# Two-layer transformer trunk with attention, convolution mixing and gated feed-forwards

A Trainium2 kernel in Tile, and a series of changes to it. Each change is traced through the code, then its result is given.

The kernel streams weight slabs by DMA, splits each into a rounded part `whi` and a remainder `wlo`, and multiplies split activations on PE, with most products arranged as seven block products. In each mixer, `outputs` computes gate pairs and the `co` and `ao` units, while a list `jobs` of deferred work, mostly on DVE and ACT, is popped one entry at each `spot()`. Gates live in `tmp` tiles, which share four slots of tag `t`, or in two `gp` slots of tag `g`. `tc.manual_schedule(engines=ORDERED)` keeps PE, DVE and ACT in code order around this part, and tracked tile accesses order the engines and DMAs against each other. The split results `mo` then feed the products `po`, which are added into `x`.

## The inputs

The reference program's inputs, by name, type and shape:

~~~text
x_prompt: float32 [1, 512, 1024]
x_sample: float32 [8, 16, 1024]
cache_k: float32 [2, 8, 256, 8, 64]
cache_v: float32 [2, 8, 256, 8, 64]
state_conv: float32 [2, 8, 2, 512]
norm_ffn1: float32 [2, 1024]
w_ffn1_gu: float32 [2, 1024, 5632]
w_ffn1_down: float32 [2, 2816, 1024]
norm_mix: float32 [2, 1024]
w_in: float32 [2, 1024, 5120]
b_gate: float32 [2, 2048]
w_conv: float32 [2, 3, 512]
rel_bias: float32 [2, 8, 257]
w_conv_out: float32 [2, 512, 1024]
w_attn_out: float32 [2, 512, 1024]
w_o: float32 [2, 1024, 1024]
norm_ffn2: float32 [2, 1024]
w_ffn2_gu: float32 [2, 1024, 5632]
w_ffn2_down: float32 [2, 2816, 1024]
norm_final: float32 [1024]
~~~

## The kernel

This version passes the check below. Parts that the changes do not touch are left out, as marked.

~~~python
from contextlib import ExitStack
import numpy as np
import concourse.bass as bass
import concourse.tile as tile
from concourse import mybir
from concourse._compat import with_exitstack
from concourse.masks import make_identity
F32 = mybir.dt.float32
F32R = mybir.dt.float32r
AF = mybir.ActivationFunctionType
ALU = mybir.AluOpType
PSUM = bass.MemoryType.PSUM
P = 128
D = 1024
L = 2
SEQ = 512
NB = 8
TS = 16
T = SEQ + NB * TS
HT = T // 2
PAST = 256
H = 8
HD = 64
AW = H * HD
CW = 512
FF = 2816
KT = D // P
FT = FF // P
FH = FT // 2
CT = CW // P
CHUNK = 64
CLIP = 128
CH = 1024
EPS = 1e-6
NEG = -1e30
USEG = 2 + TS
NP = KT // 2
NT = T // P
FFNS = {"a0": ((4, 4, 4, 4, 4, 2), 4), "b0": ((2, 4, 4, 4, 8), 0),
        "a1": ((4, 4, 4, 4, 4, 2), 0), "b1": ((3, 4, 4, 4, 4, 3), 0)}
PARTS = slice(0, 3 * P), slice(3 * P, T)
TURNS = (
# ... lines 43 to 45 left out
ROWS = (1, 2)
XT4, XN6, XT7, X21, X22, X11, XT5 = range(7)
UW = 2 + SEQ + NB * USEG
O_G1, O_GM, O_G2, O_GF = 0, L * KT, 2 * L * KT, 3 * L * KT
O_BG = O_GF + KT
O_WC = O_BG + L * 2 * KT
O_ST = O_WC + L * 3 * CT
NSM = O_ST + L * CT * NB * 2
# ... lines 54 to 59 left out
def by_seven(name, j):
    at, n = chunk_at(name, j)
    return n == 4 and at >= FFNS[name][1] and at + n < FT
# ... lines 63 to 93 left out
    def put(kind):
        out.append((kind, inside[0]))
    def plain(n):
        for kind in [8] * (n // 8) + [n % 8] * (n % 8 > 0):
            put(kind)
# ... lines 99 to 132 left out
def two(ps):
    return ps[:, :, :HT]
def halves(t):
    return t.rearrange("p (a b) -> p a b", a=2)
@with_exitstack
def trunk(ctx: ExitStack, tc: tile.TileContext, xin, wst, small, pbias, samplebias, kcache, vcache,
          yout, ko, vo, co):
    nc = tc.nc
    PE, DVE, ACT, POOL, SP = nc.tensor, nc.vector, nc.scalar, nc.gpsimd, nc.sync
    cp = ctx.enter_context(tc.tile_pool(name="cp", bufs=1))
    xp = ctx.enter_context(tc.tile_pool(name="xp", bufs=1))
    hp = ctx.enter_context(tc.tile_pool(name="hp", bufs=KT))
    wp = ctx.enter_context(tc.tile_pool(name="wp", bufs=3))
    tp = ctx.enter_context(tc.tile_pool(name="tp", bufs=4))
    sp = ctx.enter_context(tc.tile_pool(name="sp", bufs=2))
    ps = ExitStack()
    banks = {}
    def layout(name, pairs):
        ps.close()
        banks.clear()
        for tag, n in (("acc", 2 * pairs), ("pr", 4 - 4 * pairs), ("att", 4)):
            if n:
                banks[tag] = ps.enter_context(
                    tc.tile_pool(name=f"{tag}{name}", bufs=n, space=PSUM, reuse_waits="tile"))
    ORDERED = {mybir.EngineType.PE, mybir.EngineType.DVE, mybir.EngineType.Activation}
    def acc(name):
        return banks["acc"].tile([P, 2, 512], F32, tag="acc", name=name)
    def att(name):
        return banks["att"].tile([P, 512], F32, tag="att", name=name)
    def pr(name):
        return banks["pr"].tile([P, 512], F32, tag="pr", name=name)
    def tmp(name):
        return tp.tile([P, UW], F32, tag="t", name=name)[:, :T]
    def split(hi, lo, src):
        ACT.copy(hi, src)
        DVE.tensor_tensor(out=lo, in0=src, in1=hi.bitcast(F32), op=ALU.subtract)
# ... lines 169 to 179 left out
    def load(i):
        while len(raws) <= i:
            n = len(raws)
            if fourth[n] and n % 4 == 3:
                raw = pool[0].tile([P, CH], F32, tag="raw4", name=f"raw{n}", bufs=1)
            else:
                raw = wp.tile([P, CH], F32, tag="raw", name=f"raw{n}", bufs=3)
# ... lines 187 to 189 left out
    def add(out, a, b):
        DVE.tensor_tensor(out=out, in0=a, in1=b, op=ALU.add)
# ... lines 192 to 194 left out
    def source(i):
        if i >= len(slabs):
            return None
        if i not in sources:
# ... lines 199 to 204 left out
            else:
                rb = load(n + 1)
                if arg == 1 and kind == "gu":
                    st = sums[n] = pool[0].tile([P, CH], F32, tag="s65", name=f"s65_{n}", bufs=1)
# ... lines 209 to 211 left out
                elif arg == 1:
                    flush()
                    st = sums[n] = spool[0].tile([P, CH // 2], F32, tag="s6", name=f"s6_{n}", bufs=1)
# ... lines 215 to 227 left out
    def prep(i):
# ... lines 229 to 232 left out
        hi = wp.tile([P, CH], F32R, tag="whi", name=f"whi{i}", bufs=3)
        lo = wp.tile([P, CH], F32R, tag="wlo", name=f"wlo{i}", bufs=3)
# ... lines 235 to 241 left out
    def flush():
        for lo, src, hi in pending:
            DVE.tensor_tensor(out=lo, in0=src, in1=hi.bitcast(F32), op=ALU.subtract)
        pending.clear()
    used = [0]
    def slab(hold=False):
        flush()
        i = used[0]
        used[0] += 1
        while len(ready) < min(i + 2, len(slabs)):
            prep(len(ready))
            flush()
        prep(i + 2)
        if not hold:
            flush()
        return ready[i], slabs[i]
    def ahead():
        source(len(ready))
    def begin():
        prep(used[0] + 2)
    def quiet():
        used[0] += 1
        return ready[used[0] - 1]
    def chunk():
        return slab()[0]
    hold = [False]
    class Tiles:
        def __init__(self):
            self.cur = None
            self.at = self.n = 0
        def take(self):
            if self.at == self.n:
                self.cur, (kind, _, width) = slab(hold[0])
                assert kind == "plain"
                self.at, self.n = 0, width // P
            j = self.at
            self.at += 1
            return tuple(c[:, j * P : (j + 1) * P] for c in self.cur)
    tiles = Tiles()
    def soon():
        return tc.high_priority(offset=300)
    def multiply(ps, ws, xs, first, last):
        (wh, wl), (xh, xl) = ws, xs
        for j, (w, x) in enumerate(((wh, xh), (wh, xl), (wl, xh))):
            for a in range(2):
                PE.matmul(ps[:, a, :HT], w, x[:, a * HT : (a + 1) * HT],
                          start=first and j == 0, stop=last and j == 2)
# ... lines 289 to 295 left out
    def product(ps, ops, at=()):
        for _ in steps(ps, ops, at):
            pass
    def block(ps, s, half, ops, ks, start, stop):
        for kp in ks:
            w = [z[:, (half * NP + kp) * P : (half * NP + kp + 1) * P] for z in s]
            xh, xl = ops(kp)
            for j, (a, b) in enumerate(((w[0], xh), (w[0], xl), (w[1], xh))):
                PE.matmul(ps, a, b, start=start and kp == 0 and j == 0,
                          stop=stop and kp == NP - 1 and j == 2, skip_group_check=True)
    sm = cp.tile([P, NSM], F32, name="sm")
    ACT.dma_start(sm, small)
    ident = cp.tile([P, P], F32, name="ident")
    make_identity(nc, ident)
    ones = cp.tile([P, P], F32, name="ones")
    POOL.memset(ones, 1.0)
    epst = cp.tile([P, 1], F32, name="epst")
    POOL.memset(epst, EPS)
    early = cp.tile([P, 1], F32, name="early")
    less = cp.tile([P, L * KT], F32, name="less")
    POOL.tensor_scalar(out=less, in0=sm[:, O_GM : O_GM + L * KT], scalar1=-1.0, scalar2=None, op0=ALU.mult)
    xall = xp.tile([P, KT, T], F32, name="x")
    x = [xall[:, k] for k in range(KT)]
    for k in range(KT):
        SP.dma_start(x[k], xin[:, k, :])
        if k == 0:
            raws.append(wp.tile([P, CH], F32, tag="raw", name="raw0", bufs=3))
# ... lines 323 to 325 left out
    def norm(pool, name, goff, ssum):
        out = []
        for k in range(KT):
            g = sm[:, goff + k : goff + k + 1]
            hi = hp.tile([P, T], F32R, tag="hhi", name=f"hhi{name}_{k}")
            lo = hp.tile([P, T], F32R, tag="hlo", name=f"hlo{name}_{k}")
# ... lines 332 to 343 left out
        st.caps = pool.tile([P, T], F32, name=f"caps{name}")
        st.rr = pool.tile([P, T], F32, name=f"rr{name}")
# ... lines 346 to 356 left out
    class Stats:
        def __init__(self, name):
            self.name = name
            self.s = sp.tile([P, NT], F32, tag="nrms", name=f"nrms{name}", bufs=3)
            self.r = sp.tile([P, NT], F32, tag="ninv", name=f"ninv{name}", bufs=2)
# ... lines 362 to 367 left out
        def roots(self):
            ACT.activation(self.s, self.ps[:, :NT], AF.Sqrt, bias=epst[:, 0:1], scale=1.0 / D)
            DVE.reciprocal(self.r, self.s)
# ... lines 371 to 375 left out
    def scaled(out, ps, rr):
        DVE.tensor_tensor(out=halves(out), in0=two(ps), in1=halves(rr), op=ALU.mult)
    class Expand(Stats):
        def __init__(self, fp, name, goff):
            super().__init__(name)
            self.fp, self.goff = fp, goff
            self.ssum = fp.tile([P, T], F32, tag="ssum", name=f"ssum{name}", bufs=1)
            self.rho = fp.tile([P, T], F32, tag="rho", name=f"rho{name}", bufs=1)
            self.ops, self.late = [], []
            self.sq = self.rest = None
            self.known = False
        def final(self, m, square=True):
            kp, odd = divmod(m, 2)
            n = f"{self.name}_{kp}"
            if not odd:
                self.E = self.fp.tile([P, 3, HT], F32, name=f"xe{n}", tag="even", bufs=1)
                hi = self.fp.tile([P, 7, HT], F32R, name=f"xhi{n}", tag=f"xhi{kp}")
                lo = self.fp.tile([P, 7, HT], F32R, name=f"xlo{n}", tag=f"xlo{kp}")
                self.ops.append((hi, lo))
            else:
                O = self.fp.tile([P, 5, HT], F32, name=f"xo{n}", tag="odd", bufs=1)
            E = self.E
# ... lines 398 to 402 left out
            B = O[:, 3:5] if odd else E[:, 0:3:2]
            ACT.activation(B, halves(x[m]), AF.Copy, scale=g)
            if not odd:
                DVE.tensor_tensor(out=E[:, 1], in0=E[:, 0], in1=E[:, 2], op=ALU.subtract)
                self.flush()
                ACT.copy(hi[:, 5:7], E[:, 0:2])
                self.late.append((lo[:, 5:7], E[:, 0:2], hi[:, 5:7]))
            else:
# ... lines 411 to 417 left out
                self.flush()
                def rest():
                    ACT.copy(hi[:, 0:3], O[:, 0:3])
                    self.late.append((lo[:, 0:3], O[:, 0:3], hi[:, 0:3]))
                    if end:
                        self.flush()
                self.rest = rest
                if not end:
                    rest()
            if m == KT - 2:
                self.sq6 = self.sq
            elif not end:
                self.add()
        def flush(self):
            for lo, src, hi in self.late:
                DVE.tensor_tensor(out=lo, in0=src, in1=hi.bitcast(F32), op=ALU.subtract)
            self.late.clear()
# ... lines 435 to 448 left out
        def add(self):
            if self.sq is not None:
                add(self.ssum, self.ssum, self.sq)
            self.sq = None
        def total(self, ps):
            self.sums([self.ssum], ps)
        def root(self):
            ACT.activation(self.s, self.ps[:, :NT], AF.Sqrt, bias=epst[:, 0:1], scale=1.0 / D)
        def diagonal(self):
            DVE.reciprocal(self.r, self.s)
            self.turn(self.ssum, self.r)
# ... lines 460 to 467 left out
    def opening(fp, name, goff, n, put, tails):
# ... lines 469 to 471 left out
        whi, wlo = (wp.tile([P, CH], F32R, tag=f"w{t}", name=f"w{t}0", bufs=3) for t in ("hi", "lo"))
        ready.append((whi, wlo))
        for k in range(KT):
            g = sm[:, goff + k : goff + k + 1]
            hi = hp.tile([P, T], F32R, tag="hhi", name=f"hhi{name}_{k}")
            lo = hp.tile([P, T], F32R, tag="hlo", name=f"hlo{name}_{k}")
# ... lines 478 to 490 left out
        def out(i):
            j, up = divmod(i, 2)
            if not up:
                gs.append(tmp(f"g{name}_{j}"))
                if j:
# ... lines 496 to 500 left out
            u = tmp(f"u{name}_{j}") if j > 1 else fp.tile([P, T], F32, tag="cap", name=f"u{name}_{j}", bufs=5)
# ... lines 502 to 512 left out
        for i in range(2 * n):
# ... lines 514 to 537 left out
            if i == max(made):
                ex.rest()
        ahead()
        begin()
        out(2 * n - 1)
        def parts(j, u):
            hi = hp.tile([P, T], F32R, tag="hhi", name=f"ahi{name}_{j}")
            lo = hp.tile([P, T], F32R, tag="hlo", name=f"alo{name}_{j}")
            split(hi, lo, u)
            put(j, (hi, lo))
        for j in sorted(range(n), key=lambda j: j < 2):
            tails.append(lambda j=j: parts(j, us[j]))
        ex.rest = None
        return ex
    def seven(n, bank, X, c1, u2, c5, first, second, third, last):
        def new(i):
            return bank(f"m{i}{n}")[:, :HT]
        def mul(ps, s, half, x, start):
            for ks in (range(NP // 2), range(NP // 2, NP)):
                block(ps, s, half, x, ks, start, True)
                yield
        def weights():
            with tc.high_priority(offset=150):
                return chunk()
        s, pa = weights(), new("a")
        yield from mul(pa, s, 0, X["11"], True)
        with soon():
            ACT.copy(c1, pa)
        pb = new("b")
        yield from mul(pb, s, 1, X["21"], True)
        with soon():
            first(pb)
        s = weights()
        yield from mul(pa, s, 0, X["N6"], False)
# ... lines 572 to 588 left out
    def gate_up(fp, n, ex, first, tails, put, j, pair, later, at):
        pa, pb, pc = (att(f"p{i}{n}")[:, :HT] for i in "abc")
        def cap(name):
            return fp.tile([P, 2, HT], F32, tag="cap", name=f"{name}{n}", bufs=5)
        def mul(ps, s, half, x, ks, start, stop):
            block(ps, s, half, lambda kp: tuple(z[:, x] for z in ex.ops[kp]), ks, start, stop)
        def spot(name):
            step(later, f"g{at}{name}")
        every, most, end = range(NP), range(NP - 1), range(NP - 1, NP)
        g, u = tmp(f"g{n}"), tmp(f"u{n}")
        t1, t2 = slice(0, HT), slice(HT, T)
        both = cap("c1_")
        c1, u2, c5 = both[:, 0], both[:, 1], cap("c5_")[:, 0]
        rho = ex.rho
        if first:
            new = not ex.known
            s0, s1 = quiet(), quiet()
            mul(pa, s0, 0, X11, every, True, True)
            ACT.copy(c1, pa)
            if ex.rest:
                ex.rest()
            flush()
            if new:
# ... lines 612 to 617 left out
            if new:
                mul(pb, s0, 1, X21, most, True, True)
                mul(pa, s1, 0, XN6, most, False, True)
                mul(pb, s0, 1, X21, end, True, True)
                mul(pa, s1, 0, XN6, end, False, True)
            else:
                mul(pa, s1, 0, XN6, every, False, True)
                mul(pb, s0, 1, X21, every, True, True)
            ACT.copy(u2, pa)
            add(u[:, t1], pb, c1)
            for t in tails[2:]:
                t()
# ... lines 630 to 648 left out
            DVE.tensor_tensor(out=g[:, t2], in0=g[:, t2], in1=rho[:, t2], op=ALU.mult)
            if not new:
                third()
                prep(len(ready))
                flush()
            s3 = slab(True)[0]
        else:
            s0 = quiet()
            mul(pa, s0, 0, X11, every, True, True)
            ACT.copy(c1, pa)
            prep(used[0] + 1)
            spot("e1")
            for t in tails:
                t()
            tails.clear()
            spot("e2")
            flush()
            mul(pb, s0, 1, X21, every, True, True)
            add(u[:, t1], pb, c1)
            s1 = slab(True)[0]
            flush()
            mul(pa, s1, 0, XN6, every, False, True)
            ACT.copy(u2, pa)
            spot("e3")
            mul(pc, s1, 1, XT5, every, True, True)
            ACT.copy(c5, pc)
            s2 = slab(True)[0]
            spot("e4")
            mul(pa, s2, 0, XT7, every, False, True)
            add(g[:, t2], pa, c5)
# ... lines 679 to 685 left out
        mul(pa, s3, 0, XT4, every, False, True)
        DVE.tensor_tensor(out=g[:, t1], in0=pa, in1=rho[:, t1], op=ALU.mult)
        ACT.activation(g, g, AF.Silu, scale=-1.0)
        spot("e7")
        flush()
        def tail(weights=True):
# ... lines 692 to 694 left out
            hi = hp.tile([P, T], F32R, tag="hhi", name=f"ahi{n}")
            lo = hp.tile([P, T], F32R, tag="hlo", name=f"alo{n}")
# ... lines 697 to 706 left out
    class Pair:
        def __init__(self, fp, name, i, later, spots):
            self.fp, self.name, self.i, self.later, self.spots = fp, name, i, later, spots
            self.E, self.X, self.done = None, {}, 0
        def product(self, n, u, g, hi, lo):
            if self.E is None:
                z = self.E = self.fp.tile([P, 3, HT], F32, name=f"de{n}", tag="even", bufs=1)
# ... lines 714 to 716 left out
            else:
                z = self.O = self.fp.tile([P, 5, HT], F32, name=f"do{n}", tag="odd", bufs=1)
                DVE.tensor_tensor(out=z[:, 3:5], in0=halves(u), in1=halves(g), op=ALU.mult)
                at, kinds = slice(3, 5), (X21, X22)
                self.later.append(self)
                self.work = self.rest()
            flush()
            ACT.copy(halves(hi), z[:, at])
            self.low(halves(lo), halves(hi), z[:, at])
            self.keep(kinds, hi, lo)
        def low(self, lo, hi, z):
            DVE.tensor_tensor(out=lo, in0=z, in1=hi.bitcast(F32), op=ALU.subtract)
# ... lines 729 to 732 left out
        def rest(self):
            E, O = self.E, self.O
            for o, a, b in ((XN6, E[:, 1], O[:, 4]), (XT4, O[:, XN6], O[:, 3])):
                DVE.scalar_tensor_tensor(out=O[:, o], in0=a, scalar=-1.0, in1=b,
                                         op0=ALU.mult, op1=ALU.subtract)
            DVE.tensor_tensor(out=O[:, XT7], in0=O[:, 4], in1=E[:, 2], op=ALU.subtract)
            yield
            hi, lo = (hp.tile([P, T], F32R, tag=f"h{i}", name=f"t{i}{self.name}") for i in ("hi", "lo"))
            ACT.copy(halves(hi), O[:, 1:3])
            yield
            self.low(halves(lo), halves(hi), O[:, 1:3])
            self.keep((XN6, XT7), hi, lo)
            yield
            hi, lo = (self.fp.tile([P, HT], F32R, tag=f"t4{i}{self.i}", name=f"t4{i}{self.name}", bufs=1)
                      for i in ("hi", "lo"))
            ACT.copy(hi, O[:, 0])
            yield
            self.low(lo, hi, O[:, 0])
            self.keep((XT4,), hi, lo)
            yield
    def step(later, place):
        for p in later:
            while p.done < 5 and p.spots[p.done] == place:
                next(p.work)
                p.done += 1
    def down_rows(fp, n, ms, pairs, tails, later):
        A, B = (acc(f"d{i}{n}") for i in "ab")
        a, b = ([z[:, u, :HT] for u in range(2)] for z in (A, B))
        c = [att(f"dc{n}_{u}")[:, :HT] for u in range(2)]
        t1, t2 = slice(0, HT), slice(HT, T)
        second = ms[0] > 0
        def mul(ps, s, half, kind, start):
            for u in range(2):
# ... lines 766 to 772 left out
        def place(name):
            step(later, f"r{int(second)}{name}")
# ... lines 775 to 778 left out
        def stage(name, ps, scale=0.5):
            z = fp.tile([P, 2, HT], F32, tag="cap", name=f"{name}{n}", bufs=5)
# ... lines 781 to 786 left out
        def rows(r, cols):
            return xall[:, ms[r] : ms[r] + 3 : 2, cols]
        def send(z, r, cols):
            POOL.dma_start(rows(r, cols), z, accum_op=ALU.add)
        def take(ps, r, cols, scale=0.5):
            xs = rows(r, cols)
            for d, z in ((xs, two(ps)),) if ps in (A, B) else zip((xs[:, 0], xs[:, 1]), ps):
                DVE.scalar_tensor_tensor(out=d, in0=z, scalar=scale, in1=d, op0=ALU.mult, op1=ALU.add)
        s0 = quiet()
        mul(a, s0, 0, X11, True)
        c1 = stage("c1_", A)
        prep(used[0] + 1)
        begin()
        if not second:
            tail()
        flush()
        place("d1")
        mul(b, s0, 1, X21, True)
        take(B, 0, t1)
        send(c1, 0, t1)
        s1 = slab(True)[0]
        flush()
# ... lines 809 to 825 left out
        mul(a, s3, 0, XT4, False)
        take(A, 1, t1, -0.5)
        flush()
    def ffn(name, fp, ex, goff, after, end=False):
# ... lines 830 to 837 left out
        def order(engines):
            mode.close()
            mode.enter_context(tc.manual_schedule(engines=engines))
# ... lines 841 to 843 left out
        for what, a in ffn_order(name):
# ... lines 845 to 850 left out
            if what == "gu":
                pair = None
                if by_seven(name, a):
                    i, odd = divmod(a - chunk_at(name, a)[0], 2)
                    if not odd:
                        at = chunk_at(name, a)[0]
                        rows = at and by_seven(name, at - 1)
# ... lines 858 to 862 left out
            if what == "rows":
                ms, js = a
                down_rows(fp, f"{name}_{js[0]}_{ms[0]}", ms, [pairs[j] for j in js[::2]], tails, later)
                continue
            js = a[0][1]
            if js[0] == last or len(a) * len(js) >= KT:
                for t in tails:
                    t()
                tails.clear()
            if after is not None and js[0] == last:
                nxt = nxt or after()
            if end and js[0] == last:
                nxt.all([act[j] for j in js])
                break
            for m, js in a:
                if js[0] == last and m < 2 and first_two:
                    if m == 0:
                        two_pd = [acc(f"pd{name}_{js[0]}_{i}") for i in range(2)]
                        ws = [[tiles.take() for _ in js] for i in range(2)]
                        for ks in (js[:-1], js[-1:]):
                            for p, w in zip(two_pd, ws):
                                for j in ks:
                                    multiply(p, w[j - js[0]], act[j], j == js[0], j == js[-1])
                    pd = two_pd[m]
# ... lines 887 to 892 left out
                DVE.scalar_tensor_tensor(out=halves(x[m]), in0=two(pd), scalar=0.5,
                                         in1=halves(x[m]), op0=ALU.mult, op1=ALU.add)
                if not done:
                    flush()
                if nxt:
                    nxt.final(m)
        hold[0] = False
        if not nxt:
            flush()
        mode.close()
        return nxt
    def mixer(l, after):
        with tc.tile_pool(name=f"yp{l}", bufs=1, reuse_waits="tile") as yp, \
             tc.tile_pool(name=f"op{l}", bufs=1, reuse_waits="tile") as op:
            yas = yp.tile([P, CT, T], F32, name=f"ya{l}")
            h, st, stats = norm(yp, f"m{l}", O_GM + l * KT, yas[:, 0, :])
            rr = st.rr
            yc = yp.tile([P, CT, T], F32, name=f"yc{l}")
# ... lines 911 to 913 left out
            ops = Operands(l, op, h, ycs, [yas[:, c, :] for c in range(1, CT)])
            t1, t2 = slice(0, HT), slice(HT, T)
            cs = st.caps[:, t1], st.caps[:, t2], op.tile([P, HT], F32, name=f"c5{l}")
            gates = {}
            def sigmoid(g, m, scale=1.0):
                bg = O_BG + l * 2 * KT + m
                ACT.activation(g, g, AF.Sigmoid, bias=sm[:, bg : bg + 1], scale=scale)
            layout(f"a{l}", 0)
            with tc.tile_pool(name=f"mp{l}", bufs=2, reuse_waits="tile") as mp:
                cn = mp.tile([P, CT, 2 * (1 + NB)], F32, name=f"cn{l}", bufs=1)
                rr2 = mp.tile([P, T], F32, name=f"rr2{l}", bufs=1)
                def pair(n, *given):
                    return seven(f"{l}_{n}", pr, ops.X, *cs, *given)
                def upper(u):
                    return lambda pb: add(u[:, t1], pb, cs[0]), lambda pc: add(u[:, t2], pc, cs[1])
                def lower(g, scale=-1.0):
                    def by(c, src):
                        DVE.scalar_tensor_tensor(out=g[:, c], in0=src, scalar=scale, in1=rr[:, c],
                                                 op0=ALU.mult, op1=ALU.mult)
                    def second(pa):
                        add(g[:, t2], pa, cs[2])
                        by(t2, g[:, t2])
                    return second, lambda pa: by(t1, pa)
                def both(n, u, g, third, last, scale=-1.0):
                    (up1, up2), (lo2, lo1) = upper(u), lower(g, scale)
# ... lines 939 to 945 left out
                def gate_pair(m):
                    u, g = gates[m], gates[m + 1] = tmp(f"g{l}_{m}"), tmp(f"g{l}_{m + 1}")
                    def third():
                        DVE.tensor_tensor(out=u, in0=u, in1=rr, op=ALU.mult)
                        sigmoid(u, m)
                    return both(f"g{m}", u, g, third, lambda: sigmoid(g, m + 1))
# ... lines 952 to 960 left out
                        def last():
                            DVE.tensor_tensor(out=ycs[c + 1], in0=ycs[c + 1], in1=g, op=ALU.mult)
# ... lines 963 to 968 left out
            with tc.tile_pool(name=f"gp{l}", bufs=1, reuse_waits="tile") as gp, \
                 tc.manual_schedule(engines=ORDERED):
                hold[0] = True
                mo = outputs(l, gp, ops.X, st, cs, yc, yas, sigmoid, gates)
        ex = after()
        with tc.manual_schedule(engines=ORDERED):
            hold[0] = True
            pos = [acc(f"po{l}_{m}") for m in range(2)]
            ws = [[tiles.take() for _ in mo] for _ in pos]
            for ks in (range(KT // 2), range(KT // 2, KT)):
                for po, w in zip(pos, ws):
                    for k in ks:
                        multiply(po, w[k], mo[k], k == 0, k == KT - 1)
            for m in range(KT):
                if m < 2:
                    po = pos[m]
                else:
                    po = acc(f"po{l}_{m}")
                    product(po, mo)
                ex.weights(m)
                DVE.tensor_tensor(out=halves(x[m]), in0=two(po), in1=halves(x[m]), op=ALU.add)
                if m < KT - 1:
                    flush()
                ex.final(m)
        return ex
    class Operands:
        def __init__(self, l, pool, h, first, second):
            self.l, self.h = l, h
            self.ts = [tuple(pool.tile([P, 3, HT], F32R, name=f"t{i}{l}_{kp}") for i in ("hi", "lo"))
                       for kp in range(NP)]
            self.a = [halves(z) for z in first]
            self.b = [halves(second[kp % len(second)]) for kp in range(NP)]
            t1, t2 = slice(0, HT), slice(HT, T)
            of_h = lambda odd, c: lambda kp: tuple(z[:, c] for z in h[2 * kp + odd])
            made = lambda i: lambda kp: tuple(z[:, i] for z in self.ts[kp])
            self.X = {"11": of_h(0, t1), "T5": of_h(0, t2), "21": of_h(1, t1), "22": of_h(1, t2),
                      "N6": made(0), "T7": made(1), "T4": made(2)}
        def gains(self, kp):
            e, o = (O_GM + self.l * KT + k for k in (2 * kp, 2 * kp + 1))
            return sm[:, e : e + 1], sm[:, o : o + 1], less[:, o - O_GM : o - O_GM + 1]
        def minus(self, out, a, s, b):
            DVE.scalar_tensor_tensor(out=out, in0=a, scalar=s, in1=b, op0=ALU.mult, op1=ALU.subtract)
        def parts(self, hi, lo, z):
            ACT.copy(hi, z)
            DVE.tensor_tensor(out=lo, in0=z, in1=hi.bitcast(F32), op=ALU.subtract)
# ... lines 1014 to 1026 left out
        def t5(self, kp):
            self.parts(*(z[:, HT:] for z in self.h[2 * kp]), self.a[kp][:, 1])
    def outputs(l, gp, X, st, cs, yc, yas, sigmoid, gates):
        rr, t1, t2 = st.rr, slice(0, HT), slice(HT, T)
        spare = gp.tile([P, CT, T], F32, name=f"mm{l}")
        mm = [z[:, i] for z in (yc, spare) for i in range(CT)]
        x11, x21, x22, xN6, xT5, xT7, xT4 = (X[i] for i in ("11", "21", "22", "N6", "T5", "T7", "T4"))
        c1, u2, c5 = cs
        z0 = gp.tile([P, 2, T], F32, name=f"z0{l}")
        z1 = halves(st.caps)
        every = range(NP)
        jobs, mo = [], []
        def spot():
            if jobs:
                jobs.pop(0)()
        def drain():
            while jobs:
                spot()
        def accumulate(out, z):
            POOL.dma_start(out, z, accum_op=ALU.add)
        def times(out, g, scale=1.0):
            DVE.tensor_tensor(out=out, in0=out, in1=g, op=ALU.mult)
        def gate_pair(m):
            n = f"{l}_{m}"
            pa, pb, pc = (att(f"q{i}{n}")[:, :HT] for i in "abc")
            if m % 6 == 4:
                u, g = (gp.tile([P, T], F32, tag="g", name=f"g{n}{i}", bufs=2) for i in "ab")
            else:
                u, g = tmp(f"g{n}"), tmp(f"g{n}_1")
            gates[m], gates[m + 1] = u, g
            s0 = quiet()
            block(pa, s0, 0, x11, every, True, True)
            ACT.copy(c1, pa)
            prep(used[0] + 1)
            flush()
            spot()
            block(pb, s0, 1, x21, every, True, True)
            ACT.copy(u[:, t1], pb)
            accumulate(u[:, t1], c1)
            s1 = slab(True)[0]
            flush()
            block(pa, s1, 0, xN6, every, False, True)
            ACT.copy(u2, pa)
            spot()
            block(pc, s1, 1, xT5, every, True, True)
            ACT.copy(c5, pc)
            s2 = slab(True)[0]
            spot()
            block(pa, s2, 0, xT7, every, False, True)
            ACT.copy(g[:, t2], pa)
            accumulate(g[:, t2], c5)
            flush()
            ahead()
            block(pc, s2, 1, x22, every, False, True)
            ACT.copy(u[:, t2], pc)
            accumulate(u[:, t2], u2)
            s3 = slab(True)[0]
            block(pa, s3, 0, xT4, every, False, True)
            DVE.tensor_tensor(out=g[:, t1], in0=pa, in1=rr[:, t1], op=ALU.mult)
            flush()
            spot()
            def finish():
                times(u, rr)
                sigmoid(u, m)
                times(g[:, t2], rr[:, t2])
                sigmoid(g, m + 1, -1.0)
            jobs.append(finish)
        def operands(src, name):
            v = src.rearrange("p (i o) (t c) -> p i o t c", o=2, t=2)
            hi, lo = (gp.tile([P, 2, 7, HT], F32R, tag=f"x{i}", name=f"{name}{i}{l}") for i in ("hi", "lo"))
            pairs = [{k: (hi[:, i, c], lo[:, i, c]) for c, k in enumerate((XT5, XT7, XT4, XN6, X11, X21, X22))}
                     for i in range(2)]
            def low(i, c, z):
                DVE.tensor_tensor(out=lo[:, i, c], in0=z, in1=hi[:, i, c].bitcast(F32), op=ALU.subtract)
            def blocks():
                ACT.copy(hi[:, :, 4], v[:, :, 0, 0])
                for i in range(2):
                    ACT.copy(hi[:, i, 5:7], v[:, i, 1])
                low(slice(0, 2), 4, v[:, :, 0, 0])
                DVE.tensor_tensor(out=v[:, :, 0, 0], in0=v[:, :, 0, 0], in1=v[:, :, 0, 1], op=ALU.subtract)
            def sums():
                for i in range(2):
                    low(i, slice(5, 7), v[:, i, 1])
                DVE.tensor_tensor(out=v[:, :, 0, 1], in0=v[:, :, 1, 1], in1=v[:, :, 0, 1], op=ALU.subtract)
                for a, b in ((v[:, :, 0, 0], v[:, :, 1, 1]), (v[:, :, 1, 1], v[:, :, 1, 0])):
                    DVE.scalar_tensor_tensor(out=b, in0=a, scalar=-1.0, in1=b, op0=ALU.mult, op1=ALU.subtract)
            def parts():
                for i in range(2):
                    ACT.copy(hi[:, i, :4], v[:, i].rearrange("p o t c -> p (o t) c"))
            def lows():
                for i in range(2):
                    low(i, slice(0, 4), v[:, i].rearrange("p o t c -> p (o t) c"))
            jobs.extend([blocks, sums, parts, lows])
            return pairs
        def unit(name, m0, pairs, to, direct):
            n = f"{name}{l}_{m0}"
            A, B = (acc(f"{i}{n}") for i in "ab")
            C = [att(f"c{i}{n}")[:, :HT] for i in range(2)]
            a, b = ([z[:, i, :HT] for i in range(2)] for z in (A, B))
            def mul(ps, s, half, kind, start):
                for i in range(2):
                    for k, pair in enumerate(pairs):
                        kp = half * NP + 2 * i + k
                        wh, wl = (z[:, kp * P : (kp + 1) * P] for z in s)
                        xh, xl = pair[kind]
                        for j, (w, y) in enumerate(((wh, xh), (wh, xl), (wl, xh))):
                            PE.matmul(ps[i], w, y, start=start and k == 0 and j == 0,
                                      stop=k == 1 and j == 2, skip_group_check=True)
            def copy(out, ps, scale=1.0):
                for d, z in ((out, two(A if ps is a else B)),) if ps is not C else zip((out[:, 0], out[:, 1]), C):
                    ACT.activation(d, z, AF.Copy, scale=scale)
            def put(r, c, ps, z, scale=1.0):
                out = to[:, r::2, c]
                if direct:
                    for d, s, e in (((out, two(A if ps is a else B), z),) if ps is not C
                                    else [(out[:, i], C[i], z[:, i]) for i in range(2)]):
                        DVE.scalar_tensor_tensor(out=d, in0=s, scalar=scale, in1=e, op0=ALU.mult, op1=ALU.add)
                else:
                    copy(out, ps, scale)
                    accumulate(out, z)
            s0 = quiet()
            mul(a, s0, 0, X11, True)
            copy(z0[:, :, t1], a)
            prep(used[0] + 1)
            begin()
            flush()
            spot()
            mul(b, s0, 1, X21, True)
            put(0, t1, b, z0[:, :, t1])
            s1 = slab(True)[0]
            flush()
            mul(a, s1, 0, XN6, False)
            copy(z0[:, :, t2], a)
            spot()
            mul(C, s1, 1, XT5, True)
            copy(z1, C, -1.0)
            s2 = slab(True)[0]
            spot()
            mul(a, s2, 0, XT7, False)
            put(1, t2, a, z1, -1.0)
            flush()
            ahead()
            mul(C, s2, 1, X22, False)
            put(0, t2, C, z0[:, :, t2])
            s3 = slab(True)[0]
            ahead()
            mul(a, s3, 0, XT4, False)
            copy(to[:, 1::2, t1], a, -1.0)
            flush()
            spot()
        def weigh(name, m0, to, ms):
            for m in ms:
                i = m - m0
                times(to[:, i], gates[m + (KT if name == "ao" else 0)])
        def give(ms):
            for m in ms:
                hi, lo = (hp.tile([P, T], F32R, tag=f"h{i}", name=f"m{l}_{m}{i}") for i in ("hi", "lo"))
                split(hi, lo, mm[m])
                mo.append((hi, lo))
        def later(name, m0, to, then=None):
            for ms in ((m0, m0 + 2), (m0 + 1, m0 + 3)):
                def job(ms=ms):
                    weigh(name, m0, to, ms)
                    if then:
                        then(ms)
                jobs.append(job)
        xs = operands(yc, "yc")
        gate_pair(2)
        gate_pair(4)
        drain()
        unit("co", 0, xs, yc, False)
        later("co", 0, yc)
        gate_pair(6)
        unit("co", 4, xs, spare, False)
        later("co", 4, spare)
        xs = operands(yas, "ya")
        gate_pair(8)
        gate_pair(10)
        drain()
        unit("ao", 0, xs, yas, False)
        later("ao", 0, yas, lambda ms: [accumulate(mm[m], yas[:, m]) for m in ms])
        gate_pair(12)
        gate_pair(14)
        jobs.extend([lambda: give((0, 1)), lambda: give((2, 3))])
        unit("ao", 4, xs, yas, True)
        drain()
        for m in (4, 6, 5, 7):
            times(yas[:, m - 4], gates[KT + m])
            add(mm[m], mm[m], yas[:, m - 4])
        give(range(4, KT))
        return mo
    def attention(l, h, norms, stats, ops, mp, yas, ycp, both, others):
        rr = norms.rr
        npair = H // 2
        nt = T // P
        NQ = SEQ // P
        KS = PAST + TS
        bd = mp.tile([P, NB, npair, 2 * TS], F32, name=f"bd{l}", bufs=1)
        POOL.memset(bd, 0.0)
        ks = mp.tile([P, npair, NB * TS], F32, name=f"ks{l}", bufs=1)
        qa, ka = {}, {}
        def qk(p):
            q = qa[p] = mp.tile([P, T], F32, name=f"q{l}_{p}", tag="q")
            k = ka[p] = mp.tile([P, T], F32, name=f"k{l}_{p}", tag="k")
# ... lines 1231 to 1236 left out
            def keys():
                POOL.dma_start(ko[l, :, p, :], k)
                POOL.tensor_copy(ks[:, p, :], k[:, SEQ:])
            return both(f"qk{p}", q, k, queries, keys)
        def work():
# ... lines 1242 to 1244 left out
        def fill(n):
            for _ in range(n):
                next(stream, None)
# ... lines 1248 to 1262 left out
        vs = [mp.tile([P, AW], F32, name=f"v{l}_{t}", bufs=1) for t in range(nt)]
# ... lines 1264 to 1277 left out
        def scores(p):
            heads = [2 * p + e for e in range(2)]
            bias, ss, st = [], [], []
            for hh in heads:
                n = f"{l}_{hh}"
                bias.append(mp.tile([P, SEQ], F32, name=f"bias{n}", tag="bias"))
                POOL.dma_start(bias[-1], pbias[l, hh])
                POOL.memset(bias[-1][0:CHUNK, SEQ - CHUNK :], NEG)
                ss.append(mp.tile([P, offs[-1] + SEQ], F32, name=f"s{n}", tag="s") if p % 2
                          else ycp[hh % 2].rearrange("p a t -> p (a t)"))
                st.append(mp.tile([P, 4, NQ], F32, name=f"st{n}", tag="st", bufs=4))
# ... lines 1289 to 1309 left out
        def weigh(hh, s, st):
            parts = [(offs[i], (i + 1) * P) for i in range(NQ)]
            softmax(s, st, parts)
            for i, (o, w) in enumerate(parts):
                ACT.activation(s[:, o : o + w], s[:, o : o + w], AF.Copy, scale=st[:, 3, i : i + 1])
            weights[hh] = s
        def values(p):
            pt = [mp.tile([P, offs[-1] + SEQ], F32, name=f"pt{l}_{2 * p + e}", tag="pt") for e in range(2)]
# ... lines 1318 to 1354 left out
        sbias = mp.tile([P, KS], F32, name=f"sbias{l}", bufs=1)
        POOL.dma_start(sbias, samplebias[l])
        G = 4
        held, ptx = {}, [None]
        def sscores(b):
            n = f"{l}_{b}"
            kcs = []
            for e, tag in enumerate("qk"):
                kc = mp.tile([P, T], F32, name=f"kc{n}_{e}", tag=tag)
                kcs.append(kc[:, : npair // 2 * KS].rearrange("p (a k) -> p a k", k=KS))
                SP.dma_start(kcs[e][:, :, :PAST], kcache[l, b, :, e * npair // 2 : (e + 1) * npair // 2])
            vraw = mp.tile([P, offs[-1] + SEQ], F32, name=f"vc{n}", tag="s")
# ... lines 1367 to 1369 left out
            vn = mp.tile([P, SEQ], F32, name=f"vn{n}", tag="bias")[:TS, :AW]
            SP.dma_start(vn, vnew[rows])
            for e, kc in enumerate(kcs):
                POOL.tensor_copy(kc[:, :, PAST:], ks[:, e * npair // 2 : (e + 1) * npair // 2, rows])
            pss = att(f"spss{n}")[:, :KS]
            for p in range(npair):
                PE.matmul(pss[32 * p : 32 * p + 32], bd[:, b, p, :], kcs[2 * p // npair][:, p % (npair // 2), :],
                          start=True, stop=True)
            box = mp.tile([P, offs[-1] + SEQ], F32, name=f"ss{n}", tag="pt")
            s = box[:, :KS]
            st = mp.tile([P, 4, NQ], F32, name=f"sst{n}", tag="st", bufs=4)
# ... lines 1381 to 1440 left out
    def conv(l, c, pair, upper, c5, rr2, cn, y):
        n = f"{l}_{c}"
        t1, t2 = slice(0, HT), slice(HT, T)
        ct = tmp(f"ct{n}")
        u = tp.tile([P, UW], F32, name=f"u{n}", tag="t")
# ... lines 1446 to 1448 left out
        def minus(out, a, b):
            DVE.scalar_tensor_tensor(out=out, in0=a, scalar=-1.0, in1=b, op0=ALU.mult, op1=ALU.mult)
# ... lines 1451 to 1458 left out
        yield from pair(f"cv{c}", first, lambda pa: add(y[:, t2], pa, c5), third,
                        lambda pa: minus(u[:, 2 : 2 + HT], pa, ct[:, t1]))
        POOL.tensor_copy(cn[:, c, 0:2], u[:, SEQ : SEQ + 2])
        POOL.tensor_copy(cn[:, c, 2:].rearrange("p (b t) -> p b t", b=NB), us[:, :, TS:])
# ... lines 1463 to 1470 left out
    class Final:
        def __init__(self):
            self.st = Stats("f")
            self.ssum = [pool[0].tile([P, c.stop - c.start], F32, tag=t, name=f"fsum{a}", bufs=1)
                         for a, (c, t) in enumerate(zip(PARTS, ("ssum", "rho")))]
        def all(self, ops):
            ws = [[tiles.take() for _ in ops] for m in range(KT)]
            flush()
            rr = pool[0].tile([P, PARTS[0].stop], F32, tag="even", name="frr", bufs=1)
            A, B = PARTS
# ... lines 1481 to 1522 left out
        def take(self, a, m, added):
            xm = x[m][:, PARTS[a]]
            DVE.scalar_tensor_tensor(out=xm, in0=self.pd, scalar=0.5, in1=xm, op0=ALU.mult, op1=ALU.add)
            self.sq = self.ssum[a] if m == 0 else tmp(f"sqf{a}_{m}")[:, : xm.shape[1]]
            ACT.activation(self.sq, xm, AF.Square)
            if m and added:
                add(self.ssum[a], self.ssum[a], self.sq)
        def add(self, z, start=False, stop=False):
            for b in range(2):
                PE.matmul(self.ps[:, b : b + 1], z[:, b * P : (b + 1) * P], ones[:, 0:1],
                          start=start, stop=stop)
# ... lines 1534 to 1550 left out
    def open_pool(name):
        pool[0] = fp.enter_context(tc.tile_pool(name=name, bufs=1, reuse_waits="tile"))
# ... lines 1553 to 1570 left out
def _cols(w):
    k, m = w.shape
    return w.reshape(k // P, P, m // P, P).transpose(2, 0, 1, 3)
def _stream(i):
    def chunks(tiles):
        if not tiles:
            return np.zeros((0, P, CH), np.float32)
        t = np.concatenate([z.reshape(-1, P, P) for z in tiles])
# ... lines 1579 to 1581 left out
    for l in range(L):
        def ffn(name, gu, down):
# ... lines 1584 to 1586 left out
            for what, a in ffn_order(name):
# ... lines 1588 to 1597 left out
                elif what == "rows":
                    parts.append(chunks(held))
                    held = []
                    ms, js = a
                    parts.append(chunks([d[m][js[0] + o : js[-1] + 1 : 2] for r in range(2)
                                         for o in range(2) for m in ms[r::2]]))
                else:
                    held += [d[m][js[0] : js[-1] + 1] for m, js in a]
# ... lines 1606 to 1635 left out
    def cols(a):
        return a.reshape(-1, P).T
# ... lines 1638 to 1649 left out
_OUTS = {
# ... lines 1651 to 1655 left out
def kernel(**inputs):
# ... lines 1657 to 1660 left out
    for name, a in _layout(inputs).items():
        a = np.ascontiguousarray(a)
        arrays[f"in_{name}"] = a
        args.append(nc.dram_tensor(f"in_{name}", a.shape, mybir.dt.from_np(a.dtype), kind="ExternalInput").ap())
    for name, shape in _OUTS.items():
        args.append(nc.dram_tensor(f"out_{name}", shape, F32, kind="ExternalOutput").ap())
# ... lines 1667 to 1686 left out
~~~

## The check

Each version is built for the chip and then run in the instruction-level simulator with its race detector on. The run must end, and the outputs must be finite and agree with the reference within bounds. A version can fail by a data race (a PSUM bank conflict among them), a semaphore race, a deadlock, NaN or inf, wrong values, a read of memory that it has not written, or a refusal by the build. The simulator fills memory that was never written with NaN and refuses most reads of bytes that still belong to an earlier tile. Tile gives a tile its slot at its first write; tiles of one tag take their slots in the order in which the code first writes them, while other ready work may be reordered; a deadlock over slots is found when the kernel is built.

## Change 1, to the kernel above

~~~diff
--- before.py
+++ after.py
@@ -975,10 +975,11 @@
             hold[0] = True
             pos = [acc(f"po{l}_{m}") for m in range(2)]
             ws = [[tiles.take() for _ in mo] for _ in pos]
-            for ks in (range(KT // 2), range(KT // 2, KT)):
+            for ks in (range(KT // 2), (4, 6, 5, 7)):
                 for po, w in zip(pos, ws):
                     for k in ks:
                         multiply(po, w[k], mo[k], k == 0, k == KT - 1)
+            flush()
             for m in range(KT):
                 if m < 2:
                     po = pos[m]
@@ -1035,13 +1036,12 @@
         z0 = gp.tile([P, 2, T], F32, name=f"z0{l}")
         z1 = halves(st.caps)
         every = range(NP)
-        jobs, mo = [], []
+        jobs, mo = [], {}
         def spot():
             if jobs:
                 jobs.pop(0)()
-        def drain():
-            while jobs:
-                spot()
+        def rest():
+            pass
         def accumulate(out, z):
             POOL.dma_start(out, z, accum_op=ALU.add)
         def times(out, g, scale=1.0):
@@ -1090,7 +1090,7 @@
                 sigmoid(u, m)
                 times(g[:, t2], rr[:, t2])
                 sigmoid(g, m + 1, -1.0)
-            jobs.append(finish)
+            jobs.extend([rest, finish])
         def operands(src, name):
             v = src.rearrange("p (i o) (t c) -> p i o t c", o=2, t=2)
             hi, lo = (gp.tile([P, 2, 7, HT], F32R, tag=f"x{i}", name=f"{name}{i}{l}") for i in ("hi", "lo"))
@@ -1182,9 +1182,10 @@
             for m in ms:
                 hi, lo = (hp.tile([P, T], F32R, tag=f"h{i}", name=f"m{l}_{m}{i}") for i in ("hi", "lo"))
                 split(hi, lo, mm[m])
-                mo.append((hi, lo))
+                mo[m] = hi, lo
         def later(name, m0, to, then=None):
-            for ms in ((m0, m0 + 2), (m0 + 1, m0 + 3)):
+            jobs.append(rest)
+            for ms in ((m0 + 1, m0 + 3), (m0, m0 + 2)):
                 def job(ms=ms):
                     weigh(name, m0, to, ms)
                     if then:
@@ -1193,7 +1194,6 @@
         xs = operands(yc, "yc")
         gate_pair(2)
         gate_pair(4)
-        drain()
         unit("co", 0, xs, yc, False)
         later("co", 0, yc)
         gate_pair(6)
@@ -1202,19 +1202,18 @@
         xs = operands(yas, "ya")
         gate_pair(8)
         gate_pair(10)
-        drain()
         unit("ao", 0, xs, yas, False)
         later("ao", 0, yas, lambda ms: [accumulate(mm[m], yas[:, m]) for m in ms])
         gate_pair(12)
         gate_pair(14)
         jobs.extend([lambda: give((0, 1)), lambda: give((2, 3))])
         unit("ao", 4, xs, yas, True)
-        drain()
+        assert not jobs
         for m in (4, 6, 5, 7):
             times(yas[:, m - 4], gates[KT + m])
             add(mm[m], mm[m], yas[:, m - 4])
-        give(range(4, KT))
-        return mo
+            give((m,))
+        return [mo[m] for m in range(KT)]
     def attention(l, h, norms, stats, ops, mp, yas, ycp, both, others):
         rr = norms.rr
         npair = H // 2
~~~

The change removes all three `drain()` calls from `outputs`, the last in favour of an assert, pads `jobs` with empty `rest` entries, reorders the weighing jobs, splits the `mm` tiles into a dict `mo`, the last four one by one, and reorders and flushes around the `pos` products. Two things are to be checked: whether `gate_pair(6)` first writes its `tmp` tiles where slots held by `gates[0]` to `gates[3]` can be freed, and whether every job is popped before its results are read.

`gates[0]` and `gates[1]` are `tmp` tiles of the mixer and `gate_pair(2)` takes two more, so all four slots of tag `t` are held; `gate_pair(4)` uses `gp` tiles. The slots come free when `weigh` has read these gates. After `unit("co", 0, ...)`, `jobs` holds `rest`, the pair (1, 3) and the pair (0, 2). The first `spot()` of `gate_pair(6)` pops only `rest`, and `ACT.copy(u[:, t1], pb)` follows, ahead of both weighings.

ACT and DVE keep code order here. The copy waits for a slot. The slot waits for the weighing of (1, 3) on DVE, at the second spot. Ahead of it on DVE stands the `flush()` after `s1 = slab(True)`, whose subtraction reads the new slab's `hi`. That `hi` is, as in `split`, an ACT copy, which `slab` queues through `prep` behind the waiting copy. The circle is closed.

The pops suffice in number: the last four entries meet four spots in `unit("ao", 4, ...)`, but that point lies behind the circle.

Verdict: it deadlocks.

Result: the version deadlocked.

~~~text
DeadlockException: Deadlock detected!
Tile g0_6_7536 (needed by I-7567, InstTensorCopy from kernel.py::1064) is waiting for a slot of tag 't' of pool 'tp' (bufs=4); all of that tag's slots are held by g0_0_6947, g0_1_6948, g0_2_1_7135, g0_2_7134.
Tile raw102_7733 (needed by I-7734, InstDMACopy from kernel.py::188) is waiting for a slot of tag 'raw' of pool 'wp' (bufs=3); all of that tag's slots are held by raw100_7601, raw101_7623, raw99_7492.
If the tiles on a line above must be live at the same time, raise bufs= for their tag or give some of them another tag.
  line 1666, in kernel: with tile.TileContext(nc) as tc:
~~~

## Change 2, to the kernel above

~~~diff
--- before.py
+++ after.py
@@ -975,7 +975,7 @@
             hold[0] = True
             pos = [acc(f"po{l}_{m}") for m in range(2)]
             ws = [[tiles.take() for _ in mo] for _ in pos]
-            for ks in (range(KT // 2), range(KT // 2, KT)):
+            for ks in (range(KT // 2), (4, 6, 5, 7)):
                 for po, w in zip(pos, ws):
                     for k in ks:
                         multiply(po, w[k], mo[k], k == 0, k == KT - 1)
@@ -1202,7 +1202,6 @@
         xs = operands(yas, "ya")
         gate_pair(8)
         gate_pair(10)
-        drain()
         unit("ao", 0, xs, yas, False)
         later("ao", 0, yas, lambda ms: [accumulate(mm[m], yas[:, m]) for m in ms])
         gate_pair(12)
~~~

The change drops the `drain()` before `unit("ao", 0, ...)` and lets the first two `pos` products take their last four terms in the order 4, 6, 5, 7. Two things are to be checked: whether the four jobs of `operands(yas, "ya")` are all issued before `unit("ao", 0, ...)` reads `xs`, and whether `start` and `stop` still fall on the first and last matmul of each `pos` sum.

Before `gate_pair(8)`, `jobs` holds six entries: two weighings from `later("co", 4, spare)`, then `blocks`, `sums`, `parts` and `lows`. A `gate_pair` has four `spot()` calls. Those of `gate_pair(8)` pop both weighings, `blocks` and `sums`, and its `finish` is appended. Those of `gate_pair(10)` pop `parts`, `lows` and that `finish`. All of `xs` is therefore issued before the unit's first matmul. One entry is left, the `finish` of `gate_pair(10)`; the unit's first spot pops it, before `later` queues the readers of `gates[10]` and `gates[11]`.

`multiply` receives `k == 0` as `first` and `k == KT - 1`, which is 7, as `last`. The first pass begins with 0 and the tuple ends with 7, every index occurs once, and `w[k]` still meets `mo[k]`. Each half `ps[:, a, :HT]` has 320 columns in its own 2 KiB bank. The Trainium skill's PSUM page lets a starting matmul clear written bits only in its own bank, so the two interleaved sums keep their partial values.

Verdict: it passes the check.

Result: the version passed the check.

## Change 3, on top of change 2

~~~diff
--- before.py
+++ after.py
@@ -1035,13 +1035,12 @@
         z0 = gp.tile([P, 2, T], F32, name=f"z0{l}")
         z1 = halves(st.caps)
         every = range(NP)
-        jobs, mo = [], []
+        jobs, mo = [], {}
         def spot():
             if jobs:
                 jobs.pop(0)()
-        def drain():
-            while jobs:
-                spot()
+        def rest():
+            pass
         def accumulate(out, z):
             POOL.dma_start(out, z, accum_op=ALU.add)
         def times(out, g, scale=1.0):
@@ -1061,8 +1060,6 @@
             flush()
             spot()
             block(pb, s0, 1, x21, every, True, True)
-            ACT.copy(u[:, t1], pb)
-            accumulate(u[:, t1], c1)
             s1 = slab(True)[0]
             flush()
             block(pa, s1, 0, xN6, every, False, True)
@@ -1072,6 +1069,8 @@
             ACT.copy(c5, pc)
             s2 = slab(True)[0]
             spot()
+            ACT.copy(u[:, t1], pb)
+            accumulate(u[:, t1], c1)
             block(pa, s2, 0, xT7, every, False, True)
             ACT.copy(g[:, t2], pa)
             accumulate(g[:, t2], c5)
@@ -1090,7 +1089,7 @@
                 sigmoid(u, m)
                 times(g[:, t2], rr[:, t2])
                 sigmoid(g, m + 1, -1.0)
-            jobs.append(finish)
+            jobs.extend([rest, finish])
         def operands(src, name):
             v = src.rearrange("p (i o) (t c) -> p i o t c", o=2, t=2)
             hi, lo = (gp.tile([P, 2, 7, HT], F32R, tag=f"x{i}", name=f"{name}{i}{l}") for i in ("hi", "lo"))
@@ -1182,9 +1181,10 @@
             for m in ms:
                 hi, lo = (hp.tile([P, T], F32R, tag=f"h{i}", name=f"m{l}_{m}{i}") for i in ("hi", "lo"))
                 split(hi, lo, mm[m])
-                mo.append((hi, lo))
+                mo[m] = hi, lo
         def later(name, m0, to, then=None):
-            for ms in ((m0, m0 + 2), (m0 + 1, m0 + 3)):
+            jobs.append(rest)
+            for ms in ((m0 + 1, m0 + 3), (m0, m0 + 2)):
                 def job(ms=ms):
                     weigh(name, m0, to, ms)
                     if then:
@@ -1193,7 +1193,6 @@
         xs = operands(yc, "yc")
         gate_pair(2)
         gate_pair(4)
-        drain()
         unit("co", 0, xs, yc, False)
         later("co", 0, yc)
         gate_pair(6)
@@ -1208,12 +1207,12 @@
         gate_pair(14)
         jobs.extend([lambda: give((0, 1)), lambda: give((2, 3))])
         unit("ao", 4, xs, yas, True)
-        drain()
+        assert not jobs
         for m in (4, 6, 5, 7):
             times(yas[:, m - 4], gates[KT + m])
             add(mm[m], mm[m], yas[:, m - 4])
-        give(range(4, KT))
-        return mo
+            give((m,))
+        return [mo[m] for m in range(KT)]
     def attention(l, h, norms, stats, ops, mp, yas, ycp, both, others):
         rr = norms.rr
         npair = H // 2
~~~

The change removes the remaining drains, adds empty `rest` jobs, reverses the weighing pairs, moves the copy of `pb` into `u` behind the third `spot()`, and fills `mo` as a dict. Two things are to be checked: whether `gate_pair(6)` can get `tmp` slots for `u` and `g` once the weighing jobs have read `gates[0]` to `gates[3]`, and whether the spots empty `jobs` before the assert.

At `gate_pair(6)` the four slots of tag `t` hold `gates[0]` to `gates[3]`, and `jobs` is `rest`, the pair (1, 3), the pair (0, 2). The first three spots pop them in that order. `ACT.copy(u[:, t1], pb)`, the first write of `u`, now stands behind the third spot, and the first write of `g` behind that. Both weighings, and the ACT half of each slab they could be held up by on DVE, precede the copy in code. So four slots come free without needing anything behind it. `pb` and `c1` are not rewritten in between.

From there, the entries run as follows. `unit("co", 4, ...)` pops `rest` and `finish`. Seven entries then meet `gate_pair(8)` and `gate_pair(10)`, whose eight spots pop those seven and one `rest`. Three remain for `unit("ao", 0, ...)`, three more for `gate_pair(12)`, and two for `gate_pair(14)`. Finally `rest`, `finish` and two `give` jobs meet the four spots of `unit("ao", 4, ...)`, so `jobs` is empty at the assert and the dict receives all eight keys.

Verdict: it passes the check.

Result: the version passed the check.

## Change 4, on top of change 3

~~~diff
--- before.py
+++ after.py
@@ -975,10 +975,11 @@
             hold[0] = True
             pos = [acc(f"po{l}_{m}") for m in range(2)]
             ws = [[tiles.take() for _ in mo] for _ in pos]
-            for ks in (range(KT // 2), (4, 6, 5, 7)):
+            for ks in (range(KT // 2), range(KT // 2, KT)):
                 for po, w in zip(pos, ws):
                     for k in ks:
                         multiply(po, w[k], mo[k], k == 0, k == KT - 1)
+            flush()
             for m in range(KT):
                 if m < 2:
                     po = pos[m]
~~~

The change returns the last four terms of the first two `pos` products to ascending order and adds a `flush()` before the loop that adds the products into `x`. Two things are to be checked: whether the flushed `wlo` subtraction can get its slot without waiting on anything behind it in DVE order, and whether `mo[4]` to `mo[7]`, written in the order 4, 6, 5, 7, are complete for matmuls reading them in ascending order.

With `hold[0]` true, `tiles.take()` calls `slab(True)`. If the first slab of `ws` has index i, taking the second flushes slab i + 2 and prepares slab i + 3, whose subtraction stays in `pending`. Tag `wlo` has `bufs=3`, so this `lo` takes the slot of slab i, which PE releases after the last product of `pos[0]`. Those matmuls, and the first terms of `pos[1]` ahead of them on PE, read `mo` and slabs i and i + 1, whose DVE subtractions are earlier in code, and they write `acc` slots freed by the reads in `unit("ao", 4, ...)`. None of this stands behind the new `flush()` in DVE order. The additions into `x` behind it free banks only for `acc` tiles that come after the first two `po` tiles.

`give((m,))` fills `mo[4]`, `mo[6]`, `mo[5]`, `mo[7]`, and the return statement lists them by index. Each has its own `hhi` and `hlo` tile, eight of each in pool `hp`. A matmul with k = 5 waits for the split of `mo[5]`, issued before it in code and needing no `pos` product, so ascending order costs only waiting; 0 still starts and 7 still stops each sum.

Verdict: it passes the check.

Result: the version passed the check.

## Change 5, to the kernel above

~~~diff
--- before.py
+++ after.py
@@ -1202,7 +1202,6 @@
         xs = operands(yas, "ya")
         gate_pair(8)
         gate_pair(10)
-        drain()
         unit("ao", 0, xs, yas, False)
         later("ao", 0, yas, lambda ms: [accumulate(mm[m], yas[:, m]) for m in ms])
         gate_pair(12)
~~~

The change removes the `drain()` between `gate_pair(10)` and `unit("ao", 0, ...)`, leaving any queued jobs to later `spot()` calls. Two things are to be checked: whether the split parts in `xs` from `operands(yas, "ya")` are all issued before `unit("ao", 0, ...)` multiplies by them and writes `yas`, and whether the `finish` of `gate_pair(10)` is issued before `weigh` reads `gates[10]` and `gates[11]`.

`later("co", 4, spare)` queues two weighings and `operands(yas, "ya")` adds `blocks`, `sums`, `parts` and `lows`, which makes six entries. The four spots of `gate_pair(8)` pop both weighings, `blocks` and `sums`; then its `finish` goes in. In `gate_pair(10)` the first spot pops `parts`, the second `lows`, the third that `finish`, and the fourth finds nothing. The parts of `xs` and the in-place changes of `yas` are thus issued before `unit("ao", 0, ...)`. Its matmuls read the tracked `hi` and `lo` tiles, and its writes into `yas` wait for the reads of `blocks` to `lows`.

`jobs` then holds only the `finish` of `gate_pair(10)`. The unit's first `spot()`, after `mul(a, s0, 0, X11, True)`, pops it. It touches `u`, `g`, `rr` and `sm`, none of which the unit uses. `later("ao", 0, yas, ...)` runs after the unit, and its jobs are popped by the first two spots of `gate_pair(12)`. `weigh` reads `gates[m + KT]`, here 8 to 11, so the sigmoids of `gates[10]` and `gates[11]` come first and the reads depend on them.

Verdict: it passes the check.

Result: the version passed the check.

## Change 6, on top of change 3

~~~diff
--- before.py
+++ after.py
@@ -979,6 +979,7 @@
                 for po, w in zip(pos, ws):
                     for k in ks:
                         multiply(po, w[k], mo[k], k == 0, k == KT - 1)
+            flush()
             for m in range(KT):
                 if m < 2:
                     po = pos[m]
@@ -1060,6 +1061,8 @@
             flush()
             spot()
             block(pb, s0, 1, x21, every, True, True)
+            ACT.copy(u[:, t1], pb)
+            accumulate(u[:, t1], c1)
             s1 = slab(True)[0]
             flush()
             block(pa, s1, 0, xN6, every, False, True)
~~~

The change adds a `flush()` before the loop that adds the `po` products into `x`, and issues the copy of `pb` into `u[:, t1]` and its accumulate also right after the `x21` block, besides the later place. Two things are to be checked: whether `u` in `gate_pair(6)` can get a `tmp` slot at that earlier first write, and whether the repeated copy and accumulate leave `c1` counted once.

In the version it starts from, `later` queues `rest` before the weighings, so at `gate_pair(6)` `jobs` is `rest`, the pair (1, 3), the pair (0, 2). The four slots of tag `t` hold `gates[0]` to `gates[3]`, each still to be read by a weighing. The first `spot()` pops `rest` alone. After the `x21` block the new `ACT.copy(u[:, t1], pb)` becomes the first write of `u` and needs a fifth slot.

That copy waits for one weighing. The earlier one, (1, 3), is DVE work at the second spot. Ahead of it on DVE is the `flush()` after `s1 = slab(True)`, a subtraction that reads the slab's `hi`. ACT makes `hi`, the other half of the split, and in ACT's code order it is queued behind the new copy. Copy, slot, weighing, subtraction, `hi`, copy: the circle closes with zero of four slots free.

The repetition itself is harmless, since the second copy overwrites `u[:, t1]` and `c1` is then added once. The `flush()` before the `x` loop comes after `outputs`, beyond the blocked copy.

Verdict: it deadlocks.

Result: the version deadlocked.

~~~text
DeadlockException: Deadlock detected!
Tile g0_6_7540 (needed by I-7571, InstTensorCopy from kernel.py::1064) is waiting for a slot of tag 't' of pool 'tp' (bufs=4); all of that tag's slots are held by g0_0_6947, g0_1_6948, g0_2_1_7135, g0_2_7134.
Tile raw102_7739 (needed by I-7740, InstDMACopy from kernel.py::188) is waiting for a slot of tag 'raw' of pool 'wp' (bufs=3); all of that tag's slots are held by raw100_7605, raw101_7629, raw99_7496.
If the tiles on a line above must be live at the same time, raise bufs= for their tag or give some of them another tag.
  line 1668, in kernel: with tile.TileContext(nc) as tc:
~~~
